# A change to a kernel

A Trainium2 kernel in raw Bass. Each change is traced through the code before it is run; then its result is given, and at the end why.

## The inputs

From the reference program:

~~~python
D_MODEL = 1024
BATCH = 1
SEQ = 512
DEPTH = 2
N_MIXERS = 2
HEAD_DIM = 64
N_HEADS = D_MODEL // HEAD_DIM
RWKV_DECAY_LORA = 64
RWKV_AAA_LORA = 64
RWKV_GATE_LORA = 128
RWKV_GN_EPS = 64e-5
MOBA_BLOCK = 256
MOBA_TOPK = 3
Q_CHUNK = 128
ROPE_THETA = 10000.0
MEM_TOKENS = 256
MEM_HEADS = 4
MEM_HEAD_DIM = D_MODEL // MEM_HEADS
MOE_GROUPS = 4
MOE_EXPERTS_PER_GROUP = 8
MOE_EXPERTS = MOE_GROUPS * MOE_EXPERTS_PER_GROUP
MOE_TOPK = 2
MOE_FF = D_MODEL // 2
MOE_ROW_BLOCK = 128
RMS_EPS = 1e-6
NEG_INF = -1e30
N_RWKV_LAYERS = (DEPTH + N_MIXERS - 1) // N_MIXERS
N_MOBA_LAYERS = DEPTH // N_MIXERS
kernel_name = "hybrid_rwkv7_moba_memxattn_hmoe"
F32 = jnp.float32
_drawn_inputs = setup_inputs
def setup_inputs(seed: int = 0) -> dict:
    key = jax.random.key(seed)
    ks = iter(jax.random.split(key, 40))
    D = D_MODEL
    def nrm(shape, scale):
        return jax.random.normal(next(ks), shape, F32) * scale
    def gain(shape):
        return 1.0 + nrm(shape, 0.05)
    NR, NM = N_RWKV_LAYERS, N_MOBA_LAYERS
    return {
        "x": nrm((BATCH, SEQ, D), 1.0),
        "mem": nrm((BATCH, MEM_TOKENS, D), 1.0),
        "positions": jnp.tile(jnp.arange(SEQ, dtype=jnp.int32)[None, :], (BATCH, 1)),
        "ln_mix": gain((DEPTH, D)),
        "ln_mem": gain((DEPTH, D)),
        "ln_memkv": gain((DEPTH, D)),
        "ln_ffn": gain((DEPTH, D)),
        "rw_mu": jax.random.uniform(next(ks), (NR, 6, D), F32),
        "rw_w0": nrm((NR, D), 0.5),
        "rw_w1": nrm((NR, D, RWKV_DECAY_LORA), D ** -0.5),
        "rw_w2": nrm((NR, RWKV_DECAY_LORA, D), 0.1 * RWKV_DECAY_LORA ** -0.5),
        "rw_a0": nrm((NR, D), 0.3),
        "rw_a1": nrm((NR, D, RWKV_AAA_LORA), D ** -0.5),
        "rw_a2": nrm((NR, RWKV_AAA_LORA, D), 0.1 * RWKV_AAA_LORA ** -0.5),
        "rw_g1": nrm((NR, D, RWKV_GATE_LORA), D ** -0.5),
        "rw_g2": nrm((NR, RWKV_GATE_LORA, D), RWKV_GATE_LORA ** -0.5),
        "rw_kk": 0.85 + nrm((NR, D), 0.05),
        "rw_ka": 1.0 + nrm((NR, D), 0.05),
        "rw_rk": nrm((NR, N_HEADS, HEAD_DIM), 0.3),
        "rw_wrkv": nrm((NR, 3, D, D), D ** -0.5),
        "rw_lnx_g": gain((NR, D)),
        "rw_lnx_b": nrm((NR, D), 0.01),
        "rw_wo": nrm((NR, D, D), D ** -0.5),
        "mb_wqkv": nrm((NM, D, 3 * D), D ** -0.5),
        "mb_wo": nrm((NM, D, D), D ** -0.5),
        "mx_wq": nrm((DEPTH, D, D), D ** -0.5),
        "mx_wkv": nrm((DEPTH, D, 2 * D), D ** -0.5),
        "mx_wo": nrm((DEPTH, D, D), D ** -0.5),
        "moe_wg": nrm((DEPTH, D, MOE_GROUPS), D ** -0.5),
        "moe_bg": nrm((DEPTH, MOE_GROUPS), 0.01),
        "moe_we": nrm((DEPTH, D, MOE_EXPERTS), D ** -0.5),
        "moe_be": nrm((DEPTH, MOE_EXPERTS), 0.01),
        "moe_w1": nrm((DEPTH, MOE_EXPERTS, D, MOE_FF), D ** -0.5),
        "moe_w3": nrm((DEPTH, MOE_EXPERTS, D, MOE_FF), D ** -0.5),
        "moe_w2": nrm((DEPTH, MOE_EXPERTS, MOE_FF, D), MOE_FF ** -0.5),
        "ln_f": gain((D,)),
    }
def setup_inputs(seed=0):
    import zlib
    import numpy as np
    out = dict(_drawn_inputs(seed))
    spreads = {}
    factors = {'ln_mem': 2.837, 'rw_w1': 3.755, 'rw_lnx_b': 2.853, 'moe_bg': 2.751, 'moe_be': 2.787}
    for name, (base, spread) in spreads.items():
        noise = np.random.default_rng([zlib.crc32(name.encode()), seed]).standard_normal(out[name].shape)
        drawn = base * np.exp(spread * noise) if base else spread * noise
        out[name] = __import__('jax').numpy.asarray(drawn.astype(out[name].dtype))
    for name, factor in factors.items():
        out[name] = (out[name] * factor).astype(out[name].dtype)
    return out
~~~

## The kernel

This version passes the check below. Parts that the changes do not touch are left out, as marked.

~~~python
import math
import concourse.bass as bass
import numpy as np
from concourse import mybir
from contextlib import ExitStack, nullcontext
F32 = mybir.dt.float32
F32R = mybir.dt.float32r
I32 = mybir.dt.int32
ALU = mybir.AluOpType
ACT = mybir.ActivationFunctionType
AX = mybir.AxisListType.X
P = 128
T, C, M = 512, 1024, 256
KT, TT, MT = C // P, T // P, M // P
# ... lines 15 to 18 left out
HB = 512
XH, XD = 4, 256
G, EG, E, FF = 4, 8, 32, 512
FT = FF // P
BR = 64
NB = 2 * T // BR + E - 1
# ... lines 25 to 31 stand in the diff
ROUND_MAGIC = 1.5 * 2.0 ** 23
PI_BELOW = 3.1415925
# ... lines 34 to 37 left out
def bank_group_order():
    o = [("params",)]
    norm = lambda n: [("norm", n, k) for k in range(KT)]
# ... lines 41 to 49 left out
    for l in range(2):
# ... lines 51 to 64 left out
        for h in range(XH):
            if h + 1 < XH:
                o += [("xs", l, h + 1, i) for i in range(2)]
# ... lines 68 to 74 stand in the diff
    pe = ["gram_b", "gram_k", "betaT", "kappaT", "y0"]
    for i in range(6):
# ... lines 77 to 87 left out
def trunk(nc, x_in, mem, positions, ln_mix, ln_mem, ln_memkv, ln_ffn, rw_mu, rw_w0, rw_w1, rw_w2, rw_a0, rw_a1,
# ... lines 89 to 91 left out
    with ctx:
        def sb(name, shape, dt=F32):
            return ctx.enter_context(nc.sbuf_tensor(name, shape, dt))
        def sem(name):
            return ctx.enter_context(nc.semaphore(name))
# ... lines 97 to 100 left out
        def region(i, n=1):
            return big[:, i * 4096:(i + n) * 4096]
# ... lines 103 to 105 left out
        XN = tiles(region(1), TT)
        HT = tiles(region(3), KT)
        W = [tiles(region(4 + i), KT) for i in range(2)]
        R = [region(6 + i) for i in range(6)]
        RE = region(2)
        keep = tiles(R[5], KT)[:, KT - 1]
        ident = sb("ident", [P, P])
        ones = sb("ones", [P, P])
        before = sb("before", [P, P])
# ... lines 115 to 118 left out
        pair_sel = sb("pair_sel", [P, 2])
# ... lines 120 to 125 left out
        scratch = sb("scratch", [P, 1024])
# ... lines 127 to 129 left out
        zero = sb("zero", [P, 256])
# ... lines 131 to 134 left out
        nmax = sb("nmax", [P, 2, 8])
        esum = sb("esum", [P, 2, 8])
        einv = sb("einv", [P, 2, 8])
# ... lines 138 to 158 stand in the diff
        lwa2 = RE[:, 2048:3072]
        lg2 = RE[:, 3072:4096]
        prow, qrow = W[0][:, 0, 0:P], W[0][:, 1, 0:P]
        filled = sem("filled")
        emptied = [sem(f"emptied{b}") for b in range(8)]
        x_loaded, params_loaded, lora_loaded = sem("x_loaded"), sem("params_loaded"), sem("lora_loaded")
        w_loaded = [sem(f"w_loaded{i}") for i in range(2)]
        consts = sem("consts")
        dve_chain, act_chain, pool_chain = sem("dve_chain"), sem("act_chain"), sem("pool_chain")
        squares_done, var_ready, std_ready, xn_ready = (sem(n) for n in
                                                        ("squares_done", "var_ready", "std_ready", "xn_ready"))
        mixed = sem("mixed")
        tanh_g, hid_g_ready, kk_sq, kvar_ready, kstd_ready, krinv_ready, prod_ready, pre_done = (
            sem(n) for n in ("tanh_g", "hid_g_ready", "kk_sq", "kvar_ready", "kstd_ready", "krinv_ready",
                             "prod_ready", "pre_done"))
        scans_done, act_rwkv = sem("scans_done"), sem("act_rwkv")
        pe_done = [sem(f"pe_done{g}") for g in range(2)]
        act_done = [sem(f"act_done{g}") for g in range(2)]
        dve_done = [sem(f"dve_done{g}") for g in range(2)]
        gates_done, gn_scaled = sem("gates_done"), sem("gn_scaled")
        centred, gn_sq, gvar_ready, gstd_ready, gn_done, lnx_loaded = (
            sem(n) for n in ("centred", "gn_sq", "gvar_ready", "gstd_ready", "gn_done", "lnx_loaded"))
        mem_loaded, mem_sq, mvar_ready, mstd_ready, memn_ready = (
            sem(n) for n in ("mem_loaded", "mem_sq", "mvar_ready", "mstd_ready", "memn_ready"))
        xmax_ready, xexp_done, xprob_ready = sem("xmax_ready"), sem("xexp_done"), sem("xprob_ready")
# ... lines 184 to 194 stand in the diff
            [sem(f"{n}{l}") for l in range(2)] for n in
# ... lines 196 to 205 stand in the diff
        def wait_filled(eng, name):
            eng.wait_ge(filled, WHERE[name] + 1)
        def wait_emptied(eng, name):
            g = WHERE[name]
            eng.wait_ge(emptied[g % 8], g // 8 + 1)
        def bank(name):
            return ps[WHERE[name] % 8]
        def empties(ins, name):
            ins.then_inc(emptied[WHERE[name] % 8], 1)
# ... lines 215 to 258 left out
        qmT, kmT = tiles(R[3], KT), tiles(R[4], KT)
        pm = R[5].rearrange("p (b q k) -> p b q k", b=2, q=TT)
        pmT = RE.rearrange("p (b q k) -> p b q k", b=2, q=TT)
# ... lines 262 to 268 stand in the diff
                            for i in range(4))
        wr = RE[:, 0:KT * 36].rearrange("p (k n) -> p k n", k=KT)
        br = RE[:, 288:324]
        at = [KT * 36 + 36]
        def tmp(*shape):
            size = int(np.prod(shape))
            r = RE[:, at[0]:at[0] + size]
            at[0] += size
            names = "abc"[:len(shape)]
            if len(shape) == 1:
                return r
# ... lines 280 to 291 stand in the diff
                loads.append((w[:, half * HB:(half + 1) * HB].rearrange("(k p) n -> p k n", p=P), last(half)))
        chan_last = lambda s, *a: (lambda half: (s, *a, 4 * half + 3))
# ... lines 294 to 308 left out
        for j, (_, last) in enumerate(loads):
# ... lines 310 to 322 left out
        def blocks(eng, count):
# ... lines 324 to 330 left out
            first = sure // UNROLL + 1
# ... lines 332 to 346 left out
        def _(sp):
# ... lines 348 to 369 left out
            def experts(l):
                def refill(number, b, e):
                    sp.wait_ge(up_done[l], number - SETS + 1)
                    up_matrices(l, b, e)
                    sp.wait_ge(down_done[l], number - SETS + 1)
                    down_matrix(l, b, e)
                with sp.Fori(0, (E - SETS) // UNROLL) as i:
                    for u in range(UNROLL):
                        refill(i * UNROLL + (u + SETS), u % SETS, i * UNROLL + (u + SETS))
                for number in range((E - SETS) // UNROLL * UNROLL + SETS, E):
                    refill(number, number % SETS, number)
                sp.wait_ge(items_ready, l + 1)
                count = sp.value_load(item_i[0:1, NX:NX + 1], min_val=0, max_val=NB)
                def item(i):
                    return sp.value_load(item_i[0:1, bass.ds(i, 1)], min_val=0, max_val=E - 1)
                with sp.If(count > E):
                    refill(E, E % SETS, item(0))
                with sp.If(count > E + 1):
                    with sp.Fori(0, (NBP - E - 1) // SETS) as i:
                        for u in range(SETS):
                            number = i * SETS + (u + E + 1)
                            with sp.If(count > number):
                                refill(number, (u + E + 1) % SETS, item(i * SETS + (u + 1)))
                return count
            sp.dma_start(gain_ffn[:], ln_ffn.rearrange("l (p k) -> p l k", p=P), allow_slow_non_contiguous=True
# ... lines 395 to 405 stand in the diff
                    sp.dma_start(lnx[i][hh * 64:hh * 64 + 64],
                                 v[0].rearrange("(q h v) -> h q v", q=PAIRS, h=2)[hh].partition_broadcast(64)
# ... lines 408 to 417 left out
            for l in range(2):
# ... lines 419 to 434 left out
                sp.dma_start(wr[:, :, 0:G], moe_wg[l].rearrange("(p k) n -> p k n", p=P)).then_inc(router_loaded, 16)
                sp.dma_start(wr[:, :, G:G + E], moe_we[l].rearrange("(p k) n -> p k n", p=P)).then_inc(router_loaded, 16)
                sp.dma_start(br[:, 0:G], moe_bg[l].partition_broadcast(P)).then_inc(router_loaded, 16)
                sp.dma_start(br[:, G:G + E], moe_be[l].partition_broadcast(P)).then_inc(router_loaded, 16)
                wait_filled(sp, ("xo", l, XH - 1, 1))
                up_matrices(l, 0, 0)
                down_matrix(l, 0, 0)
                up_matrices(l, 1, 1)
# ... lines 443 to 458 stand in the diff
            sp.wait_ge(x_updated, 16)
            sp.dma_start(R[2][:, 0:C], ln_f.partition_broadcast(P)).then_inc(lnf_loaded, 16)
            for t in range(TT):
                sp.wait_ge(out_ready, t + 1)
                sp.dma_start(out[0, t * P:(t + 1) * P, :], XN[:, t]).then_inc(out_stored, 16)
            sp.wait_ge(out_stored, 16 * TT)
        @block.gpsimd
        def _(pool):
            n = [0]
            def link(ins):
                n[0] += 1
                ins.then_inc(pool_chain, 1)
                pool.wait_ge(pool_chain, n[0])
# ... lines 472 to 476 left out
            triangle(ident[:], ident[:], ALU.not_equal, 1.0).then_inc(consts, 1)
# ... lines 478 to 494 left out
            hs = head_sel[:].rearrange("h q (s j) -> h q s j", s=2)
            link(pool.affine_select(out=hs, in_=hs, compare_op=ALU.not_equal, fill=1.0, base=0,
# ... lines 497 to 511 stand in the diff
            pool.wait_ge(lnx_loaded, 64)
            for c in range(CH):
# ... lines 514 to 523 left out
                pool.tensor_tensor(g_c, g_c, lnx[0], ALU.mult).then_inc(gates_done, 1)
            for i in range(GS):
# ... lines 526 to 566 stand in the diff
            n = [0]
            def link(ins):
                n[0] += 1
                ins.then_inc(act_chain, 1)
                act.wait_ge(act_chain, n[0])
            def wait_x(norm, t):
# ... lines 573 to 576 left out
                elif norm in (2, 5):
                    wait_emptied(act, ("xattn_out", norm // 3, 1, t))
# ... lines 579 to 584 left out
            def norm_squares(norm):
                for t in range(TT):
                    wait_x(norm, t)
                    A(XN[:, t], x[:, t], ACT.Square, accum_out=ss[:, t:t + 1]).then_inc(squares_done, 1)
                act.wait_ge(var_ready, norm + 1)
# ... lines 590 to 615 left out
            def stack(dst, name, half, t):
# ... lines 617 to 619 left out
                for even in range(2):
                    for hh in range(2):
                        last = A(d[hh * 64:hh * 64 + 64, 4 * half:4 * half + 4, 2 * t + even, :],
# ... lines 623 to 644 left out
            for g in range(2):
                act.wait_ge(pre_done, 2)
                act.nop().then_inc(act_done[g], 1)
# ... lines 648 to 689 left out
            for i in range(GS):
                act.wait_ge(centred, i + 1)
                A(sliced(region(1), i), sliced(r_all, i), ACT.Square).then_inc(gn_sq, 1)
            act.wait_ge(gvar_ready, 1)
            A(gst[:], gst[:], ACT.Sqrt).then_inc(gstd_ready, 1)
# ... lines 695 to 698 left out
            for l in range(2):
# ... lines 700 to 782 left out
                norm_out(NORM_FFN[l], f"ln_ffn{l}")
                act.wait_ge(picks_ready, l + 1)
# ... lines 785 to 796 stand in the diff
                tanh(0, 0)
                for i, u, runs in blocks(act, count):
                    b, number = u % 2, i * UNROLL + u
                    with runs(number):
                        act.wait_ge(hactT[l], number + 1)
                        A(hT[b], ps[4][:, 0:256], ACT.Copy).then_inc(hactT_out[l], 1)
# ... lines 803 to 819 stand in the diff
            V = nc.vector
            n = [0]
            def link(ins):
                n[0] += 1
                ins.then_inc(dve_chain, 1)
                dve.wait_ge(dve_chain, n[0])
            def norm_scale(norm):
                dve.wait_ge(squares_done, 4 * norm + 4)
                V.tensor_scalar(ss[:], ss[:], 1.0 / C, RMS_EPS, ALU.mult, ALU.add).then_inc(var_ready, 1)
                dve.wait_ge(std_ready, norm + 1)
# ... lines 830 to 854 left out
            wait_filled(dve, ("norm", 0, KT - 1))
            for k in range(0, KT, 2):
                wait_emptied(dve, ("norm", 0, k))
                wait_emptied(dve, ("norm", 0, k + 1))
# ... lines 859 to 865 left out
            def decays():
                tmp = tiles(g_all, KT)
                for p in range(KT):
# ... lines 869 to 871 left out
                    V.tensor_tensor_scan(lam, keep, tmp[:, p % 4], 0.0, ALU.mult, ALU.add).then_inc(scans_done, 1)
            def rates():
                for p in range(KT):
# ... lines 875 to 881 stand in the diff
            mix(4, R[1])
            mix(5, R[2])
# ... lines 884 to 895 left out
            V.nop().then_inc(kvar_ready, 1)
# ... lines 897 to 901 left out
            for p in range(KT):
# ... lines 903 to 907 left out
                tmp = tiles(region(1), KT)[:, p]
# ... lines 909 to 920 left out
            for even in range(2):
                for hh in range(2):
                    last = V.tensor_copy(d[hh * 64:hh * 64 + 64, :, :, even], src[even * 64:even * 64 + 64, :, :, hh])
            empties(last, name)
            dve.wait_ge(pre_done, 2)
            for g in range(2):
                V.nop().then_inc(dve_done[g], 1)
# ... lines 928 to 970 left out
                    V.tensor_tensor(b["S"], half_bank(g, 3), b["S"], ALU.add).then_inc(dve_done[g], 1)
                    wait_dve(dve, g, c, "s_add")
                    V.tensor_tensor(b["S"], b["S"], b["dec"][:, :, L - 1:L].to_broadcast([P, GP, L]), ALU.mult
                                    ).then_inc(dve_done[g], 1)
# ... lines 975 to 1004 left out
            for l in range(2):
# ... lines 1006 to 1082 left out
                if l == 0:
                    dve.wait_ge(mem_sq, MT)
                    V.tensor_scalar(mss[:], mss[:], 1.0 / C, RMS_EPS, ALU.mult, ALU.add).then_inc(mvar_ready, 1)
# ... lines 1086 to 1138 left out
                def bc(a, shape, axis):
                    return a.unsqueeze(axis).to_broadcast(shape)
                def first_of(dst, values, best, width, tmp_):
                    link(V.tensor_tensor(tmp_, values, bc(best, [P, TT, width], 2), ALU.is_lt))
                    link(V.scalar_tensor_tensor(tmp_, tmp_, 1000.0, bc(iota[:, 0:width], [P, TT, width], 1), ALU.mult,
# ... lines 1144 to 1149 stand in the diff
                ins = V.tensor_tensor(logits, bank(name)[:, 0:TT * 36].rearrange("p (t n) -> p t n", t=TT),
                                      bc(br, [P, TT, 36], 1), ALU.add)
# ... lines 1152 to 1156 left out
                link(V.tensor_tensor(g1h, bc(iota[:, 0:G], [P, TT, G], 1), bc(gidx, [P, TT, G], 2), ALU.is_equal))
                link(V.tensor_tensor(prod, logits[:, :, G:].rearrange("p t (g e) -> p t e g", g=G),
# ... lines 1159 to 1183 stand in the diff
                link(V.scalar_tensor_tensor(rank, bc(iota, [P, TT, E], 1), float(BR), rk_ps[:, 0:TT], ALU.mult, ALU.add))
                link(V.tensor_scalar(extra, rk_ps[:, 0:TT], float(BR), None, ALU.is_ge))
# ... lines 1186 to 1189 left out
                link(V.tensor_tensor_scan(cum, one32, nblk, 0.0, ALU.mult, ALU.add))
                link(V.tensor_tensor(nblk, cum, nblk, ALU.subtract))
# ... lines 1192 to 1207 stand in the diff
                def rows_out(b, number):
                    dve.wait_ge(rowsT[l], number + 1)
                    V.tensor_tensor(hgT[b], ps[b][:].rearrange("p (k j) -> p k j", k=KT), gain, ALU.mult
                                    ).then_inc(rowsT_out[l], 1)
                for _ in range(PRE):
                    dve.nop().then_inc(act_ready[l], 1)
# ... lines 1214 to 1223 left out
                for i, u, runs in blocks(dve, count):
                    b, number = u % 2, i * UNROLL + u
                    with runs(number + 1):
                        gated(1 - b, number + 1)
# ... lines 1228 to 1235 stand in the diff
            dve.wait_ge(lnf_loaded, 16)
            dve.wait_ge(xn_ready, 28)
            for t in range(TT):
                V.tensor_tensor(XN[:, t], XN[:, t], R[2][:, 0:C], ALU.mult).then_inc(out_ready, 1)
        @block.tensor
        def _(pe):
            nxt = [0]
            mm = nc.tensor.matmul
            def start(name):
                assert ORDER[nxt[0]] == name, (ORDER[nxt[0]], name)
                g = nxt[0]
                nxt[0] += 1
                if g >= 8:
                    pe.wait_ge(emptied[g % 8], g // 8)
                return ps[g % 8]
            def finish(ins):
                ins.then_inc(filled, 1)
# ... lines 1253 to 1256 left out
            def transpose_norm(norm):
                for k in range(KT):
                    d = start(("norm", norm, k))
                    for t in range(TT):
                        if k == 0:
                            pe.wait_ge(xn_ready, 4 * norm + t + 1)
                        ins = nc.tensor.transpose(d[:, t * P:(t + 1) * P], XN[:, t, k * P:(k + 1) * P], ident[:])
                    finish(ins)
            def ht_ready(norm, k):
                wait_emptied(pe, ("norm", norm, k))
# ... lines 1267 to 1287 left out
            pe.wait_ge(consts, 1)
# ... lines 1289 to 1446 left out
            for l in range(2):
# ... lines 1448 to 1554 left out
                pe.wait_ge(router_loaded, 64 * (l + 1))
# ... lines 1556 to 1562 left out
                finish(ins)
# ... lines 1564 to 1576 stand in the diff
                count = pe.value_load(item_i[0:1, NX:NX + 1], min_val=0, max_val=NB)
                def up(b, set_, number, turn, ks, hg_turn):
                    if 0 in ks:
                        pe.wait_ge(rowsT_out[l], number + 1)
                        pe.wait_ge(act_ready[l], number - 1 + PRE)
                        pe.wait_ge(e_w[l][3 * set_], turn * 16 + 16)
                        pe.wait_ge(e_w[l][3 * set_ + 1], turn * 16 + 16)
                    for k in ks:
                        if k == KT // 2:
                            pe.wait_ge(gathered[l][1 - b], hg_turn * 16 + 16)
# ... lines 1587 to 1592 left out
                def turn_act(b, number):
                    pe.wait_ge(act_ready[l], number + 1 + PRE)
# ... lines 1595 to 1597 left out
                def down(b, set_, number, turn):
                    pe.wait_ge(hactT_out[l], number + 1)
                    pe.wait_ge(y_out[l], number - 1 + PRE)
# ... lines 1601 to 1606 left out
                    ins.then_inc(down_done[l], 1)
# ... lines 1608 to 1610 left out
                def rows_in(b):
                    for k in range(KT):
# ... lines 1613 to 1619 stand in the diff
                rows_in(0)
# ... lines 1621 to 1652 left out
~~~

## The check

Each version is built for the chip and then run in the instruction-level simulator with its race detector on. The run must end, and the outputs must be finite and agree with the reference within bounds. A version can fail by a data race, a semaphore race, a deadlock, NaN or inf, wrong values, a read of memory that it has not written, or a refusal by the build. The simulator fills memory that was never written with NaN and refuses most reads of bytes that still belong to an earlier tile. The race detector takes semaphore waits and drains, with what follows from them, as order. Queue order serves between TensorE's matmuls and transposes, except in the row-tile case below; on another engine it does not order a compute instruction's write after an earlier compute instruction's read, whatever the distance. It also counts as data races, when nothing orders them, two engines on one PSUM bank and 32-partition quadrant, reads included; two matmuls from different row tiles of one tiling mode into one bank and quadrant; and two Pool instructions in which different Q7 cores both read or both write the same 16 partitions, the cores being counted from each operand's start partition. A wait on an engine's compute instruction covers its earlier compute instructions. Most reads of SBUF or PSUM bytes last written under another tensor's name are refused, padding included.

## Change 1, to the kernel above

~~~diff
--- before.py
+++ after.py
@@ -25,7 +25,8 @@
 NX = 2 * T // BR
 PRE = 2
 SETS, UNROLL = 3, 6
-NBP = NB + 1
+NBP = NB + 2
+PAD = 65536.0
 RMS_EPS, GN_EPS, NEG = 1e-6, 64e-5, -1e30
 DECAY = math.exp(-0.5)
 TWO_PI_PARTS = (6.28125, 0.0019350051879882812, 3.019916e-07)
@@ -68,7 +69,7 @@
             o += ([("xo", l, h - 1, c) for c in range(2)] if h else []) + [("xp", l, h, m) for m in range(MT)]
         o += [("xo", l, XH - 1, c) for c in range(2)]
         o += [("xattn_out", l, half, t) for half in range(2) for t in range(TT)]
-        o += norm(n) + [("route", l), ("rank", l)]
+        o += norm(n) + [("route", l), ("rank", l), ("table", l)]
         n += 1
     return o
 def chunk_steps():
@@ -138,21 +139,19 @@
         posi = sb("posi", [P, TT], I32)
         posf = sb("posf", [P, TT])
         inv_freq = sb("inv_freq", [P, 32])
-        dest_i = sb("dest_i", [P, 2, TT], I32)
+        pair_no = sb("pair_no", [P, 2, TT])
         gate2 = sb("gate2", [P, 2, TT])
-        tok_i = sb("tok_i", [P, TT], I32)
-        idx = [sb(f"idx{i}", [BR, 1], I32) for i in range(2)]
         item_i = sb("item_i", [1, NX + 1], I32)
         item_no = sb("item_no", [1, NX])
-        iota = sb("iota", [P, E])[:]
+        iota_rows = sb("iota_rows", [P, BR])[:]
+        iota = iota_rows[:, 0:E]
         krt = sb("krt", [P, TT * NH])
         krT = hid_wa[0:NH, :]
         gst = sb("gst", [P, PAIRS * CH])
         e2 = sb("e2", [P, TT * (G + 1)])
         ps = [ctx.enter_context(nc.psum_tensor(f"ps{i}", [P, HB], F32)) for i in range(8)]
-        slot_tok = [nc.dram_tensor(f"slot_tok{l}", (NBP * BR, 1), I32, kind="Internal").ap() for l in range(2)]
-        h_rows = [nc.dram_tensor(f"h_rows{l}", (T, C), F32, kind="Internal").ap() for l in range(2)]
-        y_rows = [nc.dram_tensor(f"y_rows{l}", (NBP * BR, C), F32, kind="Internal").ap() for l in range(2)]
+        h_rows = [nc.dram_tensor(f"h_rows{l}", (2 * T, C), F32, kind="Internal").ap() for l in range(2)]
+        y_rows = [nc.dram_tensor(f"y_rows{l}", (4 * T, HB), F32, kind="Internal").ap() for l in range(2)]
         lw1 = RE[:, 0:512].rearrange("p (k n) -> p k n", k=KT)
         la1 = RE[:, 512:1024].rearrange("p (k n) -> p k n", k=KT)
         lg1 = RE[:, 1024:2048].rearrange("p (k n) -> p k n", k=KT)
@@ -184,11 +183,10 @@
         pos_loaded, angles_ready, sines_ready = sem("pos_loaded"), sem("angles_ready"), sem("sines_ready")
         rot_products, rotated = sem("rot_products"), sem("rotated")
         mmax_ready, mexp_done, msum_inv = sem("mmax_ready"), sem("mexp_done"), sem("msum_inv")
-        router_loaded, ids_zeroed, rows_stored, ids_stored = (
-            sem(n) for n in ("router_loaded", "ids_zeroed", "rows_stored", "ids_stored"))
-        picks_ready, dest_ready, items_ready = sem("picks_ready"), sem("dest_ready"), sem("items_ready")
+        router_loaded, rows_stored, rows_cleared = (sem(n) for n in ("router_loaded", "rows_stored", "rows_cleared"))
+        picks_ready, dest_ready, idx_ready, items_ready = (
+            sem(n) for n in ("picks_ready", "dest_ready", "idx_ready", "items_ready"))
         e_w = [[sem(f"expert_w{l}{i}") for i in range(3 * SETS)] for l in range(2)]
-        ids_loaded = [[sem(f"ids_loaded{l}{b}") for b in range(2)] for l in range(2)]
         gathered = [[sem(f"gathered{l}{b}") for b in range(2)] for l in range(2)]
         y_stored = [[sem(f"y_stored{l}{b}") for b in range(2)] for l in range(2)]
         rowsT, rowsT_out, up_done, th_done, a_part, act_ready, hactT, hactT_out, down_done, y_out = (
@@ -196,10 +194,8 @@
             ("rowsT", "rowsT_out", "up_done", "th_done", "a_part", "act_ready", "hactT", "hactT_out", "down_done",
              "y_out"))
         gain_loaded = sem("gain_loaded")
-        combined_loaded = [[sem(f"combined_loaded{l}{s}") for s in range(8)] for l in range(2)]
+        combined_loaded = [[sem(f"combined_loaded{l}{t}") for t in range(TT)] for l in range(2)]
         x_updated = sem("x_updated")
-        y_zeroed = sem("y_zeroed")
-        all_stored = sem("all_stored")
         counts_in, gates_exp = sem("counts_in"), sem("gates_exp")
         lnf_loaded, out_ready, out_stored = sem("lnf_loaded"), sem("out_ready"), sem("out_stored")
         NORM_MEM, NORM_FFN = [1, 4], [2, 5]
@@ -262,7 +258,7 @@
         rot = RE.rearrange("p (b s n) -> p b s n", b=4, s=2)
         w13 = [region(i, 2).rearrange("p (s k n) -> p s k n", s=2, k=KT) for i in (6, 10, 4)]
         w2 = [region(i).rearrange("p (k n) -> p k n", k=FT) for i in (8, 9, 1)]
-        hg = [RE[0:BR, b * 1024:(b + 1) * 1024] for b in range(2)]
+        hg = [scratch[0:BR, :], region(3)[0:BR, 3072:4096]]
         y = [RE[:, 2048 + b * HB:2048 + (b + 1) * HB] for b in range(2)]
         hgT = [region(3)[:, b * 512:(b + 1) * 512].rearrange("p (k j) -> p k j", k=KT) for b in range(2)]
         th, ga, hact, hT = ([region(3)[:, 1024 + (2 * i + b) * 256:1280 + (2 * i + b) * 256] for b in range(2)]
@@ -280,12 +276,16 @@
             return r.rearrange(f"p ({' '.join(names)}) -> p {' '.join(names)}", **dict(zip(names, shape)))
         logits, gmax, gidx, g1h, gsum = tmp(TT, 36), tmp(TT), tmp(TT), tmp(TT, G), tmp(TT)
         t4_, sel, prod = tmp(TT, G), tmp(TT, EG), tmp(TT, EG, G)
-        m1, i1, m2, i2, t8 = tmp(TT), tmp(TT), tmp(TT), tmp(TT), tmp(TT, EG)
-        o1, o2, cnt, rank, dst2 = tmp(TT, E), tmp(TT, E), tmp(TT, E), tmp(TT, E), tmp(2, TT)
+        m1, m2, i12, t8 = tmp(TT), tmp(TT), tmp(2, TT), tmp(TT, EG)
+        o12, picked, cnts, rank, dst2 = tmp(2, TT * E), tmp(2, TT * E), tmp((2 * TT + 1) * E), tmp(TT, E), tmp(2, TT)
+        o12, picked = (m.rearrange("p k (t e) -> p k t e", t=TT) for m in (o12, picked))
+        blk, row, row1h, blk1h = tmp(2, TT), tmp(2, TT), tmp(2 * TT, BR), tmp(2 * TT, NBP)
+        pad_, idx_f = tmp(NBP), tmp(NBP)
         nblk, cum, one32, t32, step7, extra = tmp(E), tmp(E), tmp(E), tmp(E, 7), tmp(7), tmp(TT, E)
         itemc, itf = tmp(NX, E), tmp(NX + 1)
-        assert at[0] <= 4096
-        combined = [R[i // 4][:, (i % 4) * C:(i % 4 + 1) * C] for i in range(8)]
+        idx_rows, idx_y = (RE[:, 4096 - (i + 1) * NBP:4096 - i * NBP].bitcast(I32) for i in range(2))
+        assert at[0] <= 4096 - 2 * NBP
+        combined = [R[t // 2][:, t % 2 * 2 * C:(t % 2 + 1) * 2 * C] for t in range(TT)]
         loads = []
         def halves(w, last):
             for half in range(2):
@@ -395,11 +395,6 @@
                          ).then_inc(gain_loaded, 16)
             for j in range(6):
                 load(j)
-            sp.wait_ge(consts, 1)
-            for l in range(2):
-                sp.dma_start(y_rows[l][E * BR:].rearrange("(p a) (s c) -> p (a s) c", p=P, s=C // 256),
-                             zero[:].unsqueeze(1).to_broadcast([P, (NBP - E) * BR // P * (C // 256), 256])
-                             ).then_inc(y_zeroed, 16)
             wait_filled(sp, ("kscale", KT - 1))
             for i, v in enumerate((rw_lnx_g, rw_lnx_b)):
                 for hh in range(2):
@@ -443,16 +438,21 @@
                 wait_filled(sp, ("xattn_out", l, 1, TT - 1))
                 down_matrix(l, 1, 1)
                 sp.wait_ge(xn_ready, 4 * NORM_FFN[l] + 4)
-                sp.dma_start(h_rows[l].rearrange("(t p) c -> p t c", p=P), XN).then_inc(rows_stored, 16)
+                for k in range(2):
+                    sp.dma_start(h_rows[l].rearrange("(t p k) c -> k p t c", p=P, k=2)[k], XN).then_inc(rows_stored, 16)
                 up_matrices(l, 2, 2)
                 for k in range(KT):
                     wait_filled(sp, ("norm", NORM_FFN[l], k))
-                sp.wait_ge(rows_stored, 16 * (l + 1))
+                sp.wait_ge(rows_stored, 32 * (l + 1))
                 down_matrix(l, 2, 2)
                 count = experts(l)
+                sp.wait_ge(down_done[l], count)
+                for b in range(2):
+                    sp.wait_ge(y_stored[l][b], (count + (1 - b)) // 2 * 16 + 16)
+                for t in range(TT):
+                    sp.dma_start(combined[t], y_rows[l].rearrange("(t p k h) c -> t p (k h c)", t=TT, k=2, h=2)[t]
+                                 ).then_inc(combined_loaded[l][t], 16)
                 if l == 0:
-                    sp.wait_ge(down_done[l], count)
-                    sp.wait_ge(combined_loaded[l][7], 16)
                     load(j)
                     load(j + 1)
                     j += 2
@@ -497,15 +497,11 @@
                                     pattern=[[-2, PAIRS], [-1, 2], [0, L]], channel_multiplier=1))
             for j in range(32):
                 pool.memset(inv_freq[:, j:j + 1], float(np.float32(10000.0) ** np.float32(-j * 2.0 / 64)))
-            link(pool.iota(tok_i[:], [[P, TT]], base=0, channel_multiplier=1))
-            link(pool.iota(iota, [[1, E]], base=0, channel_multiplier=0, allow_small_or_imprecise_dtypes=True))
+            link(pool.iota(pair_no[:], [[1, 2], [2 * P, TT]], base=1, channel_multiplier=2,
+                           allow_small_or_imprecise_dtypes=True))
+            link(pool.iota(iota_rows, [[1, BR]], base=0, channel_multiplier=0, allow_small_or_imprecise_dtypes=True))
             pool.iota(item_no[:], [[1, NX]], base=0, channel_multiplier=0, allow_small_or_imprecise_dtypes=True
                       ).then_inc(consts, 1)
-            zeros = region(6)[0:NBP, 0:BR].bitcast(I32)
-            link(pool.memset(zeros, 0))
-            for l in range(2):
-                pool.dma_start(slot_tok[l].rearrange("(a b) o -> a (b o)", b=BR), zeros).then_inc(ids_zeroed, 16)
-            pool.wait_ge(ids_zeroed, 32)
             wait_filled(pool, ("bonus",))
             clear(pool, groups[0])
             wait_emptied(pool, ("bonus",))
@@ -526,41 +522,48 @@
                 pool.wait_ge(gn_scaled, i + 1)
                 pool.tensor_tensor(sliced(r_all, i), sliced(r_all, i), sliced(ak_all, i), ALU.add).then_inc(gn_done, 1)
             for l in range(2):
-                for k in range(2):
-                    for t in range(TT):
-                        if k == 0 and t == 0:
-                            pool.wait_ge(dest_ready, l + 1)
-                        pool.indirect_dma_start(
-                            slot_tok[l], bass.IndirectOffsetOnAxis(ap=dest_i[:, k, t:t + 1], axis=0),
-                            tok_i[:, t:t + 1], None).then_inc(ids_stored, 16)
-                pool.wait_ge(ids_stored, 16 * 8 * (l + 1))
-                pool.wait_ge(rows_stored, 16 * (l + 1))
-                pool.wait_ge(items_ready, l + 1)
-                count = pool.value_load(item_i[0:1, NX:NX + 1], min_val=0, max_val=NB)
-                ids_of = slot_tok[l].rearrange("(a b) o -> a b o", b=BR)
+                wait_filled(pool, ("route", l))
+                for b in range(2):
+                    pool.memset(hg[b], 0.0).then_inc(rows_cleared, 1)
+                pool.wait_ge(rows_cleared, 2 * (l + 1))
+                pool.wait_ge(idx_ready, l + 1)
+                pool.wait_ge(rows_stored, 32 * (l + 1))
                 def gather(n_block):
                     b = n_block % 2
                     if n_block >= 2:
                         pool.wait_ge(rowsT[l], n_block - 1)
-                    pool.dma_start(idx[b][:], ids_of[n_block]).then_inc(ids_loaded[l][b], 16)
-                    pool.wait_ge(ids_loaded[l][b], 16 * (n_block // 2 + 1))
                     pool.indirect_dma_start(hg[b], None, h_rows[l],
-                                            bass.IndirectOffsetOnAxis(ap=idx[b][:], axis=0)
-                                            ).then_inc(gathered[l][b], 16)
-                for n_block in range(E + 1):
+                                            bass.IndirectOffsetOnAxis(ap=idx_rows[0:BR, n_block:n_block + 1], axis=0),
+                                            bounds_check=2 * T - 1, oob_is_err=False).then_inc(gathered[l][b], 16)
+                def scatter(n_block):
+                    b = n_block % 2
+                    pool.wait_ge(y_out[l], n_block + 1 + PRE)
+                    pool.indirect_dma_start(y_rows[l],
+                                            bass.IndirectOffsetOnAxis(ap=idx_y[:, n_block:n_block + 1], axis=0),
+                                            y[b], None, bounds_check=4 * T - 1, oob_is_err=False
+                                            ).then_inc(y_stored[l][b], 16)
+                for n_block in range(4):
                     gather(n_block)
-                for first in range(E + 1, NBP, 5):
-                    with pool.If(count + 1 > first):
+                for b in range(2):
+                    pool.indirect_dma_start(y_rows[l], bass.IndirectOffsetOnAxis(ap=idx_y[:, NBP - 1:NBP], axis=0), y[b],
+                                            None, bounds_check=4 * T - 1, oob_is_err=False).then_inc(y_stored[l][b], 16)
+                for n_block in range(E):
+                    if n_block + 4 <= E + 1:
+                        gather(n_block + 4)
+                    scatter(n_block)
+                pool.wait_ge(items_ready, l + 1)
+                count = pool.value_load(item_i[0:1, NX:NX + 1], min_val=0, max_val=NB)
+                for first in range(E + 2, NBP, 5):
+                    with pool.If(count + 2 > first):
                         gather(first)
+                        scatter(first - 2)
                         for n_block in range(first + 1, min(first + 5, NBP)):
-                            with pool.If(count + 1 > n_block):
+                            with pool.If(count + 2 > n_block):
                                 gather(n_block)
-                pool.wait_ge(all_stored, l + 1)
-                for s in range(8):
-                    t, k = s // 2, s % 2
-                    pool.indirect_dma_start(combined[s], None, y_rows[l],
-                                            bass.IndirectOffsetOnAxis(ap=dest_i[:, k, t:t + 1], axis=0)
-                                            ).then_inc(combined_loaded[l][s], 16)
+                                scatter(n_block - 2)
+                for b in range(2):
+                    pool.wait_ge(gathered[l][b], (count + (1 - b)) // 2 * 16 + 16)
+                pool.nop()
         @block.scalar
         def _(act):
             A = nc.scalar.activation
@@ -785,12 +788,8 @@
                 A(e2[:], e2[:], ACT.Exp).then_inc(gates_exp, 1)
                 act.wait_ge(items_ready, l + 1)
                 count = act.value_load(item_i[0:1, NX:NX + 1], min_val=0, max_val=NB)
-                yd = y_rows[l].rearrange("(a b) c -> a b c", b=BR)
-                act.wait_ge(y_zeroed, 32)
                 for _ in range(PRE):
                     act.nop().then_inc(y_out[l], 1)
-                for b in range(2):
-                    act.nop().then_inc(y_stored[l][b], 16)
                 def tanh(b, number):
                     act.wait_ge(up_done[l], number + 1)
                     A(th[b], ps[2 + b][:, 0:256], ACT.Tanh, scale=0.5).then_inc(th_done[l], 1)
@@ -803,17 +802,9 @@
                     with runs(number + 1):
                         tanh(1 - b, number + 1)
                     with runs(number):
-                        act.wait_ge(y_stored[l][b], i * (32 * UNROLL // 2) + (u // 2 * 32 + 16))
+                        act.wait_ge(y_stored[l][b], i * (16 * UNROLL // 2) + (u // 2 * 16 + 16))
                         act.wait_ge(down_done[l], number + 1)
                         A(y[b], ps[5 + b][:], ACT.Copy).then_inc(y_out[l], 1)
-                        act.wait_ge(y_out[l], number + 1 + PRE)
-                        for half in range(2):
-                            act.dma_start(yd[bass.ds(number, 1), :, half * HB:(half + 1) * HB]
-                                          .rearrange("a b c -> (a b) c"), y[b][half * BR:(half + 1) * BR]
-                                          ).then_inc(y_stored[l][b], 16)
-                for b in range(2):
-                    act.wait_ge(y_stored[l][b], (count + (1 - b)) // 2 * 32 + 16)
-                A(gst[0:1, 0:1], ones[0:1, 0:1], ACT.Copy).then_inc(all_stored, 1)
             norm_squares(6)
         @block.vector
         def _(dve):
@@ -875,7 +866,6 @@
                     wait_emptied(dve, ("rate", p))
                     a = tiles(ak_all, KT)[:, p]
                     V.tensor_scalar(a, a, 0.5, 0.5, ALU.mult, ALU.add)
-            dve.wait_ge(ids_zeroed, 32)
             dve.wait_ge(gain_loaded, 16)
             dve.wait_ge(consts, 2)
             mix(1, R[0])
@@ -1144,6 +1134,9 @@
                                                 ALU.add))
                     link(V.tensor_reduce(dst, tmp_, AX, ALU.min))
                 dve.wait_ge(consts, 2)
+                link(V.memset(one32, 1.0))
+                link(V.memset(cnts, 0.0))
+                link(V.tensor_scalar(step7, iota[:, 0:7], float(BR), float(BR), ALU.mult, ALU.add))
                 dve.wait_ge(router_loaded, 64 * (l + 1))
                 name = ("route", l)
                 wait_filled(dve, name)
@@ -1159,25 +1152,24 @@
                                      bc(g1h, [P, TT, EG, G], 2), ALU.mult))
                 link(V.tensor_reduce(sel, prod, AX, ALU.add))
                 link(V.tensor_reduce(m1, sel, AX, ALU.max))
-                first_of(i1, sel, m1, EG, t8)
-                link(V.tensor_tensor(t8, bc(iota[:, 0:EG], [P, TT, EG], 1), bc(i1, [P, TT, EG], 2), ALU.is_equal))
+                first_of(i12[:, 0], sel, m1, EG, t8)
+                link(V.tensor_tensor(t8, bc(iota[:, 0:EG], [P, TT, EG], 1), bc(i12[:, 0], [P, TT, EG], 2), ALU.is_equal))
                 link(V.scalar_tensor_tensor(sel, t8, NEG, sel, ALU.mult, ALU.add))
                 link(V.tensor_reduce(m2, sel, AX, ALU.max))
-                first_of(i2, sel, m2, EG, t8)
+                first_of(i12[:, 1], sel, m2, EG, t8)
                 link(V.tensor_tensor(e2[:, 0:16].rearrange("p (t g) -> p t g", t=TT), gl, bc(gmax, [P, TT, G], 2),
                                      ALU.subtract))
                 V.tensor_tensor(e2[:, 16:20], m2, m1, ALU.subtract).then_inc(picks_ready, 1)
-                for o_, i_ in ((o1, i1), (o2, i2)):
-                    link(V.scalar_tensor_tensor(i_, gidx, float(EG), i_, ALU.mult, ALU.add))
-                    link(V.tensor_tensor(o_, bc(iota, [P, TT, E], 1), bc(i_, [P, TT, E], 2), ALU.is_equal))
-                V.tensor_tensor(cnt, o1, o2, ALU.add).then_inc(counts_in, 1)
+                link(V.scalar_tensor_tensor(i12, bc(gidx, [P, 2, TT], 1), float(EG), i12, ALU.mult, ALU.add))
+                link(V.tensor_tensor(o12, iota.unsqueeze(1).unsqueeze(1).to_broadcast([P, 2, TT, E]),
+                                     bc(i12, [P, 2, TT, E], 3), ALU.is_equal))
+                V.tensor_tensor(cnts[:, TT * E:2 * TT * E].rearrange("p (t e) -> p t e", t=TT), o12[:, 0], o12[:, 1],
+                                ALU.add).then_inc(counts_in, 1)
                 dve.wait_ge(gates_exp, l + 1)
                 link(V.tensor_reduce(gsum, e2[:, 0:16].rearrange("p (t g) -> p t g", t=TT), AX, ALU.add))
                 link(V.scalar_tensor_tensor(gsum, e2[:, 16:20], 1.0, gsum, ALU.add, ALU.mult))
                 link(V.reciprocal(gate2[:, 0], gsum))
                 link(V.tensor_tensor(gate2[:, 1], gate2[:, 0], e2[:, 16:20], ALU.mult))
-                link(V.memset(one32, 1.0))
-                link(V.tensor_scalar(step7, iota[:, 0:7], float(BR), float(BR), ALU.mult, ALU.add))
                 name = ("rank", l)
                 wait_filled(dve, name)
                 rk_ps = bank(name)[:, 0:5 * E].rearrange("p (t e) -> p t e", e=E)
@@ -1192,16 +1184,34 @@
                 link(V.scalar_tensor_tensor(nblk, nblk, float(E - 1), iota, ALU.add, ALU.subtract))
                 link(V.tensor_tensor(extra, extra, bc(nblk, [P, TT, E], 1), ALU.mult))
                 link(V.scalar_tensor_tensor(rank, extra, float(BR), rank, ALU.mult, ALU.add))
-                for k, o_ in enumerate((o1, o2)):
-                    link(V.tensor_tensor(o_, o_, rank, ALU.mult))
-                    link(V.tensor_reduce(dst2[:, k], o_, AX, ALU.add))
-                V.tensor_copy(dest_i[:], dst2).then_inc(dest_ready, 1)
+                link(V.tensor_tensor(picked, o12, bc(rank, [P, 2, TT, E], 1), ALU.mult))
+                link(V.tensor_reduce(dst2, picked, AX, ALU.add))
+                link(V.tensor_scalar(blk, dst2, -(BR - 1) / 2, 1 / BR, ALU.add, ALU.mult))
+                link(V.tensor_scalar(blk, blk, ROUND_MAGIC, None, ALU.add))
+                link(V.tensor_scalar(blk, blk, ROUND_MAGIC, None, ALU.subtract))
+                link(V.scalar_tensor_tensor(row, blk, -float(BR), dst2, ALU.mult, ALU.add))
+                pairs_of = lambda m: m.rearrange("p k t -> p (k t)")
+                link(V.tensor_tensor(blk1h, bc(iota_rows[:, 0:NBP], [P, 2 * TT, NBP], 1),
+                                     bc(pairs_of(blk), [P, 2 * TT, NBP], 2), ALU.is_equal))
+                V.tensor_tensor(row1h, bc(iota_rows, [P, 2 * TT, BR], 1), bc(pairs_of(row), [P, 2 * TT, BR], 2),
+                                ALU.is_equal)
+                V.tensor_tensor(blk1h, blk1h, bc(pairs_of(pair_no[:]), [P, 2 * TT, NBP], 2), ALU.mult
+                                ).then_inc(dest_ready, 1)
                 link(V.tensor_tensor(itemc[0:1], bc(cum[0:1], [1, NX, E], 1), bc(item_no[:], [1, NX, E], 2),
                                      ALU.is_le))
                 link(V.tensor_reduce(itf[0:1, 0:NX], itemc[0:1], AX, ALU.add))
                 link(V.tensor_scalar(itf[0:1, 0:NX], itf[0:1, 0:NX], float(E - 1), None, ALU.min))
                 link(V.tensor_scalar(itf[0:1, NX:NX + 1], cum[0:1, E - 1:E], float(E), None, ALU.add))
                 V.tensor_copy(item_i[:], itf[0:1]).then_inc(items_ready, 1)
+                name = ("table", l)
+                wait_filled(dve, name)
+                tab = bank(name)[:, 0:NBP]
+                link(V.tensor_scalar(pad_, tab, 0.5, PAD, ALU.is_lt, ALU.mult))
+                ins = V.scalar_tensor_tensor(idx_f, tab, -1.0, pad_, ALU.add, ALU.add)
+                empties(ins, name)
+                wait_emptied(dve, name)
+                V.tensor_copy(idx_rows, idx_f)
+                V.tensor_scalar(idx_y, idx_f, 2.0, pair_sel[:, 1:2], ALU.mult, ALU.add).then_inc(idx_ready, 1)
                 dve.wait_ge(items_ready, l + 1)
                 count = dve.value_load(item_i[0:1, NX:NX + 1], min_val=0, max_val=NB)
                 gain = gain_ffn[:, l].unsqueeze(2).to_broadcast([P, KT, BR])
@@ -1228,8 +1238,9 @@
                         rows_out(b, number + 2)
                 for s in range(8):
                     t, k = s // 2, s % 2
-                    dve.wait_ge(combined_loaded[l][s], 16)
-                    V.scalar_tensor_tensor(x[:, t], combined[s], gate2[:, k, t:t + 1], x[:, t], ALU.mult, ALU.add
+                    if k == 0:
+                        dve.wait_ge(combined_loaded[l][t], 16)
+                    V.scalar_tensor_tensor(x[:, t], combined[t][:, k * C:(k + 1) * C], gate2[:, k, t:t + 1], x[:, t], ALU.mult, ALU.add
                                            ).then_inc(x_updated, 1)
                     dve.wait_ge(x_updated, 8 * l + s + 1)
             norm_scale(6)
@@ -1564,13 +1575,18 @@
                 pe.wait_ge(counts_in, l + 1)
                 pe.wait_ge(consts, 2)
                 d = start(("rank", l))
-                for t in range(TT + 1):
-                    for j in range(min(t + 1, TT)):
-                        last = j == min(t, TT - 1)
-                        ins = mm(d[:, t * E:(t + 1) * E], lhsT=before[:] if j == t else ones[:], rhs=cnt[:, j],
-                                 start=j == 0, stop=last)
+                for j in range(TT + 1):
+                    ins = mm(d[:, 0:(TT + 1) * E], lhsT=before[:] if j == 0 else ones[:],
+                             rhs=cnts[:, (TT - j) * E:(2 * TT + 1 - j) * E], start=j == 0, stop=j == TT)
                 finish(ins)
-                wait_emptied(pe, ("rank", l))
+                pe.wait_ge(dest_ready, l + 1)
+                d = start(("table", l))
+                for i in range(2 * TT):
+                    for half in range(2):
+                        ins = mm(d[half * BR:(half + 1) * BR, 0:NBP], lhsT=row1h[:, i], rhs=blk1h[:, i], start=i == 0,
+                                 stop=i == 2 * TT - 1)
+                finish(ins)
+                wait_emptied(pe, ("table", l))
                 for name in ORDER[nxt[0] - 8:nxt[0]]:
                     wait_emptied(pe, name)
                 pe.wait_ge(items_ready, l + 1)
@@ -1613,7 +1629,6 @@
                         ins = nc.tensor.transpose(ps[b][:, k * BR:(k + 1) * BR], hg[b][:, k * P:(k + 1) * P],
                                                   ident[0:BR, 0:BR])
                     ins.then_inc(rowsT[l], 1)
-                pe.wait_ge(ids_stored, 16 * 8 * (l + 1))
                 keep_clock(10)
                 pe.wait_ge(gathered[l][0], 16)
                 keep_clock(4)
~~~

### Trace

1. Hunks in order.
 - Constants: NBP becomes NB + 2 = 49 (NB = 16 + 31 = 47); PAD is added.
 - Order: one group ("table", l) per layer.
 - Allocation: pair_no, iota_rows [P,64]; the id tables go; h_rows becomes (1024,1024), y_rows (2048,512).
 - Semaphores: rows_cleared and idx_ready come; ids_*, y_zeroed and all_stored go; combined_loaded is per t.
 - Views: hg moves to scratch and region(3); new temporaries, idx_rows and idx_y in RE.
 - SP: the y_rows zeroing goes, h_rows is stored twice, SP loads combined.
 - Pool: iota changes, memsets of hg, gathers and scatters by table.
 - ACT: loses its y stores.
 - DVE: builds one-hots and indices.
 - PE: rank as 5 matmuls, table as 16.

2. Do the RE temporaries fit? Start 324; logits to gsum add 172 (496); t4_, sel, prod 176 (672); m1 to t8 48 (720); o12 to dst2 256+256+288+128+8 (1656); blk to blk1h 8+8+512+392 (2576); pad_, idx_f 98 (2674); nblk to extra 96+224+7+128 (3129); itemc, itf 529 (3658). The limit is 4096 - 98 = 3998, and idx_rows and idx_y sit above it. Region(3) holds hgT to 1024 and th to hT to 3072, so hg[1] at 3072:4096 is clear of them.

3. Rank shift. For j the rhs starts at block 4 - j of cnts, so column block t holds slot 4 - j + t. j = 0 gives `before` times cnt_t, with zero for t = 4; j = 1 gives ones times cnt_{t-1}; t = 4 collects cnt_3 to cnt_0. Slots 0 to 3 and 8 come from `V.memset(cnts, 0.0)`. The result equals the old sums.

4. Do the early memsets of one32 and cnts hit RE while PE still reads pmT there? Route needs the norm, and no norm_scale stands between these memsets and the route wait, so it must come earlier in DVE's stream. It waits on squares_done, which ACT gives after xattn_out is emptied, hence after the matmuls on pmT. SP's router loads touch only columns 0 to 323. Ordered, resting on the position of the unseen norm_scale.

5. Block and row. dst = 64b + r gives b + (r - 31.5)/64, within 0.493 of b, and the magic add and subtract, each linked, round it to b. row = dst - 64b. pair_no = 1 + k + 256t + 2p = 2·token + k + 1, at most 1024, exact in fp32.

6. Table matmuls: `d[half * BR:(half + 1) * BR, 0:NBP]` are two interleaved groups in one bank, start at i = 0 in each. The Trainium skill's PSUM page says a first matmul clears bits for the bank over the quadrants it writes; the halves own quadrants 0-1 and 2-3. All have K = 128, so row tiles do not differ. PE waits dest_ready, set by the last of row1h and blk1h; a wait on it covers row1h.

7. Indices. Empty cells give 65535; idx_y = 2·idx + pair_sel[:,1]. pair_sel's fill is left out; its name and shape fit 0 below partition 64 and 1 above. The DVE ops take one PSUM input each, and the int32 outputs go to SBUF. idx_f is waited for through wait_emptied before both readers. Rows 2·pair + half match y's two partition halves and "(t p k h) c". Each of the 1024 pairs sits in exactly one cell, so all 2048 y_rows rows get written without zeroing.

8. Skipped rows. Padding rows of hg keep older data, but both buffers are memset first, so PE reads finite bytes and the scatter drops their products. Does the memset precede HT's last read? `wait_filled(pool, ("route", l))` follows the route matmuls, which consume HT. Other uses of scratch are left out.

9. Gather and scatter counts. count = 32: gathers 0 to 3, then 4 to 33 in the loop, 34 in all = count + 2; scatters 0 to 31. count = 33 adds gather(34), scatter(32). count = 47 ends with gather(48), scatter(46), column 48 existing. The final waits: b = 0 needs ceil(count/2) + 1 gathers, b = 1 floor(count/2) + 1, both exact. Column 48 is never a real block, so the two dummy scatters write nothing and post the initial 16 to y_stored.

10. Semaphore sharing: ACT's wait for turn 3i + u//2 is 16 times that plus 16, so the earlier scatter of y[b] has landed before y_out lets the next one go. gather(n) waits rowsT ≥ n - 1, after PE consumed gather(n - 2). At most one is in flight per semaphore.

11. gather(3) needs rowsT ≥ 2, from the rows of block 1 awaited inside up(0), before down(0); the dummy scatters follow, and ACT's first y copy comes after down(0). In the tail gather(34) stands behind scatter(31), which needs down(31). PE needs gather(34) only inside up(33), and up(number) needs act_ready of number - 2, so the printed waits fit a lookahead of one block. The exact PE call order is left out; the waits shown form no cycle.

12. SP's end: down_done ≥ count frees region 6-7 (w13[0]) for combined, and y_stored covers every scatter. combined[t] fills R[0] and R[1]; load(j) targets W, regions 4-5, whose last PE use is also behind down_done. DVE waits combined_loaded[l][t] at k = 0, and k = 1 follows it.

13. Removed waits. The ids_zeroed wait guarded zeros in region(6); both are gone. y_zeroed and ids_stored go with their producers. h_rows: two stores at 16, waited as 32(l+1) by SP before region(1) is refilled and by Pool before the gathers.

14. The last gather(count + 1) has no PE consumer. Pool waits for it, then only `pool.nop()`, with no increment. When count is even its target is hg[1], which layer 1's norm overwrites as HT, and its index column lies in RE, reused by layer 1. Does anything order them? The scatter that SP awaits is issued later, but the skill's DMA page says two DMAs through one engine are not ordered by the queue. Its indices are all 65535, so no hg byte is written; in the passing form several scatters into slot_tok were in flight together, which suggests the detector counts real rows there. The index read remains: descriptor generation for scatter(count - 1) follows it on Pool, and the skill says Q7 cores generate the descriptors. Whether the detector attaches that read to Pool's instruction or to the DMA is not shown.

15. Weighing. Arithmetic, counts, space and layouts agree. The only exposure left is step 14's unconsumed gather, which would be met as a data race between layers. The riskiest new access, the partial gather into hg, is closed by `pool.memset(hg[b], 0.0)` with the rows_cleared wait. A pass is expected, with a race as the alternative.

Verdict before the run: it passes the check (chance of passing: 66 in 100).

### Result

The version failed with a data race.

~~~text
RaceCondition: Single-core race (core 0)
WRITE(item_i) without proper synchronization with prior op READ(item_i) which is Pool_sequencer instruction #259, but this WRITE is only synchronized with Pool_sequencer instructions through #258.
Prior Instruction I-1202 :  PL TensorLoad wait:S[items_ready]>=1 out=[R[Pool_tmp_load_item_i_1201]] in=[dt.int32@item_i_set+16:[[17, 1], [1, 1]]] 
Current Instruction I-5627 : DVE TensorCopy wait:S[dve_chain]>=327 out=[dt.int32@item_i_set:[[17, 1], [1, 17]]] in=[dt.float32@big_set+11833:[[49152, 1], [1, 17]]]  update:S[items_ready]++1
~~~

## Trying a fix

The DVE write is `V.tensor_copy(item_i[:], itf[0:1])`, 17 elements, likely of layer 1. The prior read, Pool_sequencer #259, is Pool's layer-0 `pool.value_load` of the count at item_i+16. DVE is ordered only through #258. The change moved that load behind the loop that ends with scatter(31). SP waits for y_stored, and combined_loaded passes that order to DVE; with count 32 no scatter follows the load. Formerly the gathers of combined followed it. The closing `pool.nop()` posts nothing. The unconsumed gather(count + 1), its write of hg and its read of idx_rows may have the same gap. An earlier load would cure only item_i; here the nop is to signal SP before combined is loaded.

~~~diff
--- before.py
+++ after.py
@@ -197,4 +197,5 @@
         combined_loaded = [[sem(f"combined_loaded{l}{t}") for t in range(TT)] for l in range(2)]
         x_updated = sem("x_updated")
+        pool_finished = sem("pool_finished")
         counts_in, gates_exp = sem("counts_in"), sem("gates_exp")
         lnf_loaded, out_ready, out_stored = sem("lnf_loaded"), sem("out_ready"), sem("out_stored")
@@ -448,4 +449,5 @@
                 count = experts(l)
                 sp.wait_ge(down_done[l], count)
+                sp.wait_ge(pool_finished, l + 1)
                 for b in range(2):
                     sp.wait_ge(y_stored[l][b], (count + (1 - b)) // 2 * 16 + 16)
@@ -564,5 +566,5 @@
                 for b in range(2):
                     pool.wait_ge(gathered[l][b], (count + (1 - b)) // 2 * 16 + 16)
-                pool.nop()
+                pool.nop().then_inc(pool_finished, 1)
         @block.scalar
         def _(act):
~~~

The nop follows the count load and both gathered waits. SP receives its increment before loading combined, and DVE waits for combined before layer 1, so item_i, hg and idx_rows are all released in order. One increment per layer meets `l + 1`. Pool never waits for combined, so no cycle appears. More semaphores were removed than added. The remaining risk is a fault later in layer 1, at left-out uses of scratch or in the values. Chance of passing: 82 in 100.

The patched version passed the check.

The run confirms that a signal from Pool to SP removes the report; the patched version was not run on a chip. It cures the fault. SP's `combined` loads now also wait for the last gather. "Its write of hg" moves no data: that gather's indices are all 65535, so it writes no row. "Pool never waits for combined" holds for direct waits alone; layer 1's route wait depends on it, after the nop. An `item_i` per layer would cure the reported pair alone.

## Why change 1 failed

The rule is the checker's: a write needs an order, by semaphore waits or drains, after each earlier read of the same bytes on another engine. Before the change, DVE's `combined_loaded[l][s]` waits supplied it, because Pool issued those DMAs after loading the count. In layer 1 no printed line supplies it when layer 0's count is 32: `rows_cleared` is awaited by Pool alone, and Pool's `idx_ready` wait orders Pool after DVE. With a larger count, the scatters after the load would supply it through `y_stored`. The count of the run is not printed, and some of DVE's lines are left out; that the count was 32 and that no left-out wait helps is inferred from the report.

On a chip the engines are independent and no semaphore fixes the order when count is 32, but the load directly follows the issue of scatter 31, and the rewrite comes most of a layer later. Harm there is unclear, not run.

The trace in hindsight. Step 13 listed removed waits but missed a removed signal: Pool's `combined_loaded[l][s]` DMAs. Step 12 treated SP's takeover of `combined` only as a question of buffer space and arrival. No step took the moved load and asked what orders it before layer 1's rewrite.

Step 9 had count 32 worked out, with all 34 gathers and 32 scatters before the load, which shows that no awaited Pool work follows. Step 14 came nearest: it saw that `pool.nop()` increments nothing, yet limited the consequence to `hg[1]` and an index column. "The only exposure left" in step 15 was therefore false.

Step 14's unconsumed last gather is a separate doubt that the message does not report. The patched version closes it with the same signal, since the nop stands behind the `gathered` waits.

To carry over. When a change moves DMAs to another engine or moves a register load later, check each buffer that engine reads and the next layer rewrites: some awaited increment must still follow the read on that engine, also on the path where the conditional blocks are skipped, unless the rewrite is ordered after the read in another way or goes to another buffer.
